# A change to a kernel

A Trainium2 kernel in Tile for eight cores. Each change is traced through the code before it is run; then its result is given, and at the end why.

## The inputs

From the reference program:

~~~python
D_MODEL = 2048
BATCH = 1
SEQ = 512
DEPTH = 1
CHUNK = 64
N_MIXERS = 4
CONV_KERNEL = 31
LN_EPS = 1e-5
RWKV_HEAD_DIM = 64
RWKV_HEADS = D_MODEL // RWKV_HEAD_DIM
DECAY_LORA = 96
AAA_LORA = 96
GATE_LORA = 256
GN_EPS = 64e-5
SHORT_KERNEL = 3
FOX_HEAD_DIM = 128
FOX_HEADS = D_MODEL // FOX_HEAD_DIM
Q_BLOCK = 128
D_FF = 4 * D_MODEL
RMS_EPS = 1e-6
kernel_name = "hybrid_conformer_rwkv7_shortconv_fox_trunk"
~~~

The reference program's inputs, by name, type and shape, before any split over the cores:

~~~text
x: bfloat16 [1, 512, 2048]
norm1_g: bfloat16 [1, 2048]
norm2_g: bfloat16 [1, 2048]
mlp_w1: bfloat16 [1, 2048, 8192]
mlp_w2: bfloat16 [1, 8192, 2048]
cc_w_in: bfloat16 [1, 2048, 4096]
cc_b_in: bfloat16 [1, 4096]
cc_dw: bfloat16 [1, 31, 2048]
cc_dw_b: bfloat16 [1, 2048]
cc_ln_g: bfloat16 [1, 2048]
cc_ln_b: bfloat16 [1, 2048]
cc_w_out: bfloat16 [1, 2048, 2048]
cc_b_out: bfloat16 [1, 2048]
rw_mu: bfloat16 [0, 6, 2048]
rw_w_rkv: bfloat16 [0, 3, 2048, 2048]
rw_w0: bfloat16 [0, 2048]
rw_w1: bfloat16 [0, 2048, 96]
rw_w2: bfloat16 [0, 96, 2048]
rw_a0: bfloat16 [0, 2048]
rw_a1: bfloat16 [0, 2048, 96]
rw_a2: bfloat16 [0, 96, 2048]
rw_g1: bfloat16 [0, 2048, 256]
rw_g2: bfloat16 [0, 256, 2048]
rw_k_k: bfloat16 [0, 2048]
rw_k_a: bfloat16 [0, 2048]
rw_r_k: bfloat16 [0, 32, 64]
rw_gn_g: bfloat16 [0, 2048]
rw_gn_b: bfloat16 [0, 2048]
rw_w_o: bfloat16 [0, 2048, 2048]
sc_w_in: bfloat16 [0, 2048, 6144]
sc_conv_w: bfloat16 [0, 3, 2048]
sc_w_out: bfloat16 [0, 2048, 2048]
fx_w_qkvf: bfloat16 [0, 2048, 6160]
fx_b_f: bfloat16 [0, 16]
fx_w_o: bfloat16 [0, 2048, 2048]
final_g: bfloat16 [2048]
~~~

## The kernel

This version passes the check below.

~~~python
from contextlib import ExitStack
import concourse.bass as bass
from concourse import mybir
BF = mybir.dt.bfloat16
F32 = mybir.dt.float32
ACT = mybir.ActivationFunctionType
ALU = mybir.AluOpType
AX = mybir.AxisListType
ALL = [list(range(8))]
M8 = ("core_a", "core_b", "hbm")
D = 2048
T = 512
KT = 16
KB = 1024
def input_shard_spec():
    return {
        "mlp_w1": (None, None, M8),
        "mlp_w2": (None, None, M8),
        "cc_w_out": (None, None, M8),
        "cc_dw": (None, None, M8),
        "cc_dw_b": (None, M8),
        "cc_ln_g": (None, M8),
        "cc_ln_b": (None, M8),
        "cc_b_out": (None, M8),
        "norm2_g": (None, M8),
        "final_g": (M8,),
    }
def kernel(tc, ins, outs):
    nc = tc.nc
    out = outs[0][0]
    pid = nc.sync.partition_id()
    with ExitStack() as ctx:
        sb = lambda name, bufs=1: ctx.enter_context(tc.sbuf_pool(name=name, bufs=bufs))
        big, ov, w1p, wp, hp, cp, sp = (sb(n) for n in ("big", "ov", "w1p", "wp", "hp", "cp", "sp"))
        pacc = ptp = ctx.enter_context(tc.psum_pool(name="pacc", bufs=6))
        pms = ctx.enter_context(tc.psum_pool(name="pms", bufs=2))
        xs = [big.tile([128, 2, D], BF, name=f"xs{h}", offset=8 * KB * h) for h in range(2)]
        xT = [big.tile([128, KT, 256], BF, name=f"xT{h}", offset=(16 + 8 * h) * KB) for h in range(2)]
        win = [big.tile([128, 4, 512], BF, name=f"win{c}", offset=(32 + 4 * c) * KB) for c in range(4)]
        ust = big.tile([128, 8, 32 + T], BF, name="ust", offset=48 * KB)
        wb = big.tile([128, 64, 32], BF, name="wb", offset=48 * KB + 8704)
        u = big.tile([128, 2, 4 + T], BF, name="u", offset=48 * KB + 12800)
        ctx.enter_context(tc.manual_schedule())
        x = ins["x"][0]
        w_in = ins["cc_w_in"][0].rearrange("(kt p) (i c) -> p kt i c", p=128, i=2)
        pbg = cp.tile([16, 128], BF, name="pbg")
        pb = cp.tile([14, 128], BF, name="pb")
        dwr = cp.tile([31, 256], BF, name="dwr")
        b_in = ins["cc_b_in"][0].rearrange("(i c) -> i c", i=2)
        xd = x.rearrange("(h t p) c -> h p t c", h=2, p=128)
        def load_x(h, i):
            nc.sync.dma_start(out=xs[h][:, :, 1024 * i:1024 * i + 1024], in_=xd[h, :, :, 1024 * i:1024 * i + 1024])
        def load_win(c):
            for i in range(2):
                nc.sync.dma_start(out=win[c][:, :, 256 * i:256 * i + 256], in_=w_in[:, 4 * c:4 * c + 4, i, bass.ds(pid * 256, 256)])
        load_x(0, 0)
        nc.scalar.dma_start(out=pbg[:], in_=ins["norm1_g"][0].rearrange("(k p) -> k p", p=128))
        load_x(0, 1)
        nc.scalar.dma_start(out=dwr[:], in_=ins["cc_dw"][0])
        for c in range(4):
            load_win(c)
        load_x(1, 0)
        load_x(1, 1)
        for i in range(2):
            nc.sync.dma_start(out=pb[10 + 2 * i:12 + 2 * i, :], in_=b_in[i, bass.ds(pid * 256, 256)].rearrange("(k p) -> k p", p=128))
        xo = wp.tile([128, 4, 256], BF, name="xo")
        nc.sync.dma_start(out=xo[:], in_=x[:, bass.ds(pid * 256, 256)].rearrange("(t p) c -> p t c", p=128))
        wout = wp.tile([128, KT, 256], BF, name="wout")
        wod = ins["cc_w_out"][0].rearrange("(kt p) c -> p kt c", p=128)
        for i in range(2):
            nc.sync.dma_start(out=wout[:, 8 * i:8 * i + 8, :], in_=wod[:, 8 * i:8 * i + 8, :])
        w1 = [w1p.tile([128, KT, 256], BF, name=f"w1_{i}", offset=8 * KB * i) for i in range(4)]
        w1d = ins["mlp_w1"][0].rearrange("(kt p) c -> p kt c", p=128)
        w2 = [big.tile([128, 8, 256], BF, name=f"w2_{m}", offset=4 * KB * m) for m in range(8)]
        w2d = ins["mlp_w2"][0].rearrange("(r m p) c -> p r m c", m=8, p=128)
        def load_w1(i, k, gate=True):
            if gate:
                nc.gpsimd.memset(w1[i][0:1, 8 * k, 0:2], 0.0)
            nc.sync.dma_start(out=w1[i][:, 8 * k:8 * k + 8, :], in_=w1d[:, 8 * k:8 * k + 8, 256 * i:256 * i + 256])
        def load_w2(m):
            nc.gpsimd.memset(w2[m][0:1, 0, 0:2], 0.0)
            nc.sync.dma_start(out=w2[m][:], in_=w2d[:, :, m, :])
        gF = cp.tile([128, 256], BF, name="gF")
        warm = cp.tile([128, 1], F32, name="warm")
        nc.vector.memset(warm[:], 0.0)
        nc.scalar.activation(warm[:], warm[:], ACT.Silu)
        ident = cp.tile([128, 128], BF, name="ident")
        identf = cp.tile([128, 128], F32, name="identf")
        for t_ in (ident, identf):
            nc.gpsimd.memset(t_[:], 0.0)
            nc.gpsimd.affine_select(out=t_[:], in_=t_[:], compare_op=ALU.not_equal, fill=1.0, base=0, pattern=[[-1, 128]], channel_multiplier=1)
        mhalf = cp.tile([128, 2], F32, name="mhalf")
        nc.gpsimd.memset(mhalf[:], -0.5)
        rev = cp.tile([31, 32], BF, name="rev")
        nc.gpsimd.memset(rev[:], 0.0)
        nc.gpsimd.affine_select(out=rev[:], in_=rev[:], compare_op=ALU.not_equal, fill=0.5, base=-30, pattern=[[1, 32]], channel_multiplier=1)
        ones = cp.tile([128, 1], BF, name="ones")
        onesf = cp.tile([128, 128], F32, name="onesf")
        nc.gpsimd.memset(ones[:], 1.0)
        nc.gpsimd.memset(onesf[:], 1.0)
        nc.gpsimd.memset(u[:, :, 0:4], 0.0)
        nc.gpsimd.memset(ust[:, :, 0:32], 0.0)
        for i, n in enumerate(["cc_dw_b", "cc_ln_g", "cc_ln_b", "cc_b_out", "norm2_g"]):
            nc.gpsimd.dma_start(out=pb[2 * i:2 * i + 2, :], in_=ins[n][0].rearrange("(k p) -> k p", p=128))
        wps = pms.tile([128, 128], F32, tag="ms", name="wps")
        for i in range(26):
            nc.tensor.matmul(wps[:], lhsT=ident[:], rhs=ident[:], start=True, stop=True)
        gps = pms.tile([128, 16], BF, tag="ms", name="gps")
        nc.tensor.transpose(gps[:], pbg[:], ident[0:16, 0:16])
        parg = cp.tile([128, 16], F32, name="parg")
        nc.vector.tensor_copy(parg[:], gps[:])
        par = cp.tile([128, 14], F32, name="par")
        hbg = cp.tile([128, 2], F32, name="hbg")
        def params():
            pps = pms.tile([128, 14], BF, tag="ms", name="pps")
            nc.tensor.transpose(pps[:], pb[:], ident[0:14, 0:14])
            nc.vector.tensor_copy(par[:], pps[:])
            nc.vector.tensor_scalar(hbg[:], par[:, 12:14], 0.5, None, ALU.mult)
        col = lambda b: (lambda m: par[:, b + m:b + m + 1])
        g1 = lambda kt: parg[:, kt:kt + 1]
        dwb, lng, lnb, bo, g2, bv = col(0), col(2), col(4), col(6), col(8), col(10)
        wc = cp.tile([128, 64], BF, name="wc")
        mask = cp.tile([128, 32], BF, name="mask")
        def taps():
            wcp = pms.tile([128, 8, 8], F32, tag="ms", name="wcp")
            for g in range(8):
                for j in range(4):
                    nc.tensor.matmul(wcp[32 * j:32 * j + 32, g, :], lhsT=dwr[:, 32 * g:32 * g + 32], rhs=rev[:, j::4], start=True, stop=True, tile_position=(0, 32 * j))
            nc.vector.tensor_copy(wc[:], wcp[:].rearrange("p g b -> p (g b)"))
        def block_taps():
            nc.vector.tensor_reduce(out=mask[:], in_=ident[:].rearrange("p (j c) -> p c j", j=4), axis=AX.X, op=ALU.max)
            nc.gpsimd.tensor_tensor(wb[:], wc[:].unsqueeze(2).to_broadcast([128, 64, 32]), mask[:].unsqueeze(1).to_broadcast([128, 64, 32]), ALU.mult)
        ssq = cp.tile([128, 4, 2], F32, name="ssq")
        rstd1 = cp.tile([128, 4], F32, name="rstd1")
        rB = cp.tile([128, T], F32, name="rB")
        def tr_mm(h, c):
            tp = ptp.tile([128, 4, 256], BF, tag="bank", name="tp")
            for k in range(4):
                for t in range(2):
                    nc.tensor.transpose(tp[:, k, t * 128:(t + 1) * 128], xs[h][:, t, (4 * c + k) * 128:(4 * c + k + 1) * 128], ident[:])
            return tp
        def tr_evac(h, c, tp):
            for k in range(4):
                kt = 4 * c + k
                if c % 2 == 0:
                    nc.vector.tensor_scalar(xT[h][:, kt, :], tp[:, k, :], g1(kt), None, ALU.mult)
                else:
                    nc.scalar.activation(xT[h][:, kt, :], tp[:, k, :], ACT.Copy, scale=g1(kt))
        def sumsq_s(h, t, i):
            junk = sp.tile([128, 1024], BF, tag="junk", name="junk")
            nc.scalar.activation(junk[:], xs[h][:, t, 1024 * i:1024 * i + 1024], ACT.Square, accum_out=ssq[:, 2 * h + t, i:i + 1])
        def sumsq_v(h, t, i):
            xv = xs[h][:, t, 1024 * i:1024 * i + 1024]
            junk2 = sp.tile([128, 1024], BF, tag="junk2", name="junk2")
            nc.vector.scalar_tensor_tensor(junk2[:], xv, 1.0, xv, ALU.mult, ALU.mult, accum_out=ssq[:, 2 * h + t, i:i + 1])
        def rstd(h):
            s1 = sp.tile([128, 2], F32, tag="s1", name="s1", bufs=2)
            nc.vector.tensor_reduce(out=s1[:], in_=ssq[:, 2 * h:2 * h + 2, :], axis=AX.X, op=ALU.add)
            nc.vector.tensor_scalar(s1[:], s1[:], 1.0 / D, 1e-6, ALU.mult, ALU.add)
            nc.gpsimd.tensor_tensor(rstd1[:, 2 * h:2 * h + 2], s1[:], mhalf[:], ALU.pow)
        def rstd_rows(h):
            dg = sp.tile([128, 2, 128], F32, tag="dg", name="dg")
            rp = pms.tile([128, 256], F32, tag="ms", name="rp")
            for t in range(2):
                nc.vector.tensor_scalar(dg[:, t, :], identf[:], rstd1[:, 2 * h + t:2 * h + t + 1], None, ALU.mult)
                nc.tensor.matmul(rp[:, t * 128:(t + 1) * 128], lhsT=onesf[:], rhs=dg[:, t, :], start=True, stop=True)
            nc.scalar.copy(rB[:, 256 * h:256 * h + 256], rp[:])
        def glu_pre(h, m, pv, pg):
            r = rB[:, 256 * h:256 * h + 256]
            tg = sp.tile([128, 256], F32, tag="tg", name="tg", bufs=2)
            nc.vector.tensor_tensor(tg[:], pg, r, ALU.mult)
            tv = sp.tile([128, 256], F32, tag="tv", name="tv", bufs=2)
            nc.vector.tensor_tensor(tv[:], pv, r, ALU.mult)
            th = sp.tile([128, 256], F32, tag="th", name="th", bufs=2)
            nc.scalar.activation(th[:], tg[:], ACT.Tanh, bias=hbg[:, m:m + 1], scale=0.5)
            tb = sp.tile([128, 256], F32, tag="tb", name="tb", bufs=2)
            nc.scalar.activation(tb[:], tv[:], ACT.Identity, bias=bv(m))
            return th, tb
        def glu_post(h, m, th, tb):
            nc.vector.scalar_tensor_tensor(u[:, m, 4 + 256 * h:260 + 256 * h], th[:], 1.0, tb[:], ALU.add, ALU.mult)
        def s1_mm(h, m, vg, kt, ps):
            nc.tensor.matmul(ps[:], lhsT=win[kt // 4][:, kt % 4, vg * 256 + m * 128:vg * 256 + (m + 1) * 128], rhs=xT[h][:, kt, :], start=kt == 0, stop=kt == KT - 1)
        def conv_sel(h, m, gb):
            t0 = 256 * h
            sel = ptp.tile([128, 2, 256], F32, tag="bank", name="sel")
            for gg in range(2):
                gi = 2 * gb + gg
                for j in range(4):
                    nc.tensor.matmul(sel[32 * j:32 * j + 32, gg, :], lhsT=ident[:, 32 * gi:32 * gi + 32], rhs=u[:, m, 4 + t0 - j:260 + t0 - j], start=True, stop=True, tile_position=(0, 32 * j))
            return sel
        def conv_sel_evac(h, m, gb, eng, sel):
            t0 = 256 * h
            g0 = 4 * m + 2 * gb
            dst = ust[:, g0:g0 + 2, 32 + t0:288 + t0]
            if eng == "v":
                nc.vector.tensor_copy(dst, sel[:])
            else:
                nc.scalar.copy(dst, sel[:])
        def conv_taps(h, m):
            t0 = 256 * h
            cv = pacc.tile([128, 256], F32, tag="bank", name="cv")
            for b in range(8):
                for gi in range(4):
                    g = 4 * m + gi
                    nc.tensor.matmul(cv[32 * gi:32 * gi + 32, :], lhsT=wb[:, 8 * g + b, :], rhs=ust[:, g, 32 + t0 - 4 * b:288 + t0 - 4 * b], start=b == 0, stop=b == 7, tile_position=(0, 32 * gi))
            return cv
        def conv_evac(m, cv, u2, u2s):
            nc.vector.tensor_scalar(u2[:, m, :], cv[:], dwb(m), None, ALU.add)
            nc.scalar.activation(u2s[:, m, :], cv[:], ACT.Square, bias=dwb(m))
        def conv_stats(h, u2, u2s):
            st = pms.tile([128, 4], F32, tag="ms", name="st")
            for i, src in enumerate((u2, u2s)):
                for t in range(2):
                    for m in range(2):
                        nc.tensor.matmul(st[:, 2 * i + t:2 * i + t + 1], lhsT=src[:, m, t * 128:(t + 1) * 128], rhs=ones[:], start=m == 0, stop=m == 1)
            stm = cp.tile([128, 4], F32, name=f"stm{h}")
            nc.vector.tensor_copy(stm[:], st[:])
            return stm
        def ln_rstd(sta):
            tot = sp.tile([128, 4], F32, tag="tot", name="tot", bufs=2)
            nc.vector.tensor_reduce(out=tot[:], in_=sta[:].rearrange("p r t -> p t r"), axis=AX.X, op=ALU.add)
            mr = sp.tile([128, 4], F32, tag="mr", name="mr", bufs=2)
            var = sp.tile([128, 2], F32, tag="var", name="var", bufs=2)
            nc.vector.tensor_scalar(mr[:, 0:2], tot[:, 0:2], 1.0 / D, None, ALU.mult)
            nc.vector.tensor_tensor(var[:], mr[:, 0:2], mr[:, 0:2], ALU.mult)
            nc.vector.scalar_tensor_tensor(var[:], tot[:, 2:4], 1.0 / D, var[:], ALU.mult, ALU.subtract)
            nc.vector.tensor_scalar(var[:], var[:], 0.0, 1e-5, ALU.max, ALU.add)
            nc.gpsimd.tensor_tensor(mr[:, 2:4], var[:], mhalf[:], ALU.pow)
            return mr
        def ln_rows(mr):
            sm = pms.tile([128, 4, 128], F32, tag="ms", name="sm")
            dgl = sp.tile([128, 4, 128], F32, tag="dgl", name="dgl")
            for i in range(4):
                nc.vector.tensor_scalar(dgl[:, i, :], identf[:], mr[:, i:i + 1], None, ALU.mult)
                nc.tensor.matmul(sm[:, i, :], lhsT=onesf[:], rhs=dgl[:, i, :], start=True, stop=True)
            return sm
        def ln_silu(h, u2, sm, send):
            smv = sm[:].rearrange("p (a t) c -> p a (t c)", a=2)
            d = sp.tile([128, 2, 256], BF, tag="d", name="d")
            nn = sp.tile([128, 2, 256], BF, tag="nn", name="nn")
            for m in range(2):
                smine = cp.tile([128, 256], BF, name=f"smine{h}{m}")
                nc.vector.tensor_tensor(d[:, m, :], u2[:, m, :], smv[:, 0, :], ALU.subtract)
                nc.vector.tensor_tensor(nn[:, m, :], d[:, m, :], smv[:, 1, :], ALU.mult)
                nc.scalar.activation(smine[:], nn[:, m, :], ACT.Silu, bias=lnb(m), scale=lng(m))
                send(m, smine)
        x1t = cp.tile([128, 4, 256], BF, name="x1t")
        def wout_stage(h, sall, send):
            t0 = 256 * h
            x1g = [cp.tile([128, 256], BF, name=f"x1g{h}{mo}") for mo in range(2)]
            x1b = sp.tile([128, 2, 256], BF, tag="x1b", name="x1b")
            ys = []
            for mo in range(2):
                y = pacc.tile([128, 256], F32, tag="bank", name="y")
                for t in range(2):
                    nc.tensor.matmul(y[:, t * 128:(t + 1) * 128], lhsT=xo[:, 2 * h + t, mo * 128:(mo + 1) * 128], rhs=ident[:], start=t == 0, stop=False, skip_group_check=True)
                for i in range(KT):
                    m, r = i // 8, i % 8
                    nc.tensor.matmul(y[:], lhsT=wout[:, 2 * r + m, mo * 128:(mo + 1) * 128], rhs=sall[m][:, r, :], start=False, stop=i == KT - 1, skip_group_check=True)
                nc.vector.tensor_scalar(x1g[mo][:], y[:], bo(mo), g2(mo), ALU.add, ALU.mult)
                send(mo, x1g[mo])
                nc.scalar.activation(x1b[:, mo, :], y[:], ACT.Identity, bias=bo(mo))
            return x1b
        def wout_sq(x1b):
            x1s = sp.tile([128, 2, 256], BF, tag="x1s", name="x1s")
            nc.scalar.activation(x1s[:], x1b[:], ACT.Square)
            return x1s
        def wout_rest(h, x1b, x1s):
            sq = pms.tile([128, 2], F32, tag="ms", name="sq")
            for t in range(2):
                for mo in range(2):
                    nc.tensor.matmul(sq[:, t:t + 1], lhsT=x1s[:, mo, t * 128:(t + 1) * 128], rhs=ones[:], start=mo == 0, stop=mo == 1)
            sqm = cp.tile([128, 2], F32, name=f"sqm{h}")
            nc.vector.tensor_copy(sqm[:], sq[:])
            for t in range(2):
                tp = ptp.tile([128, 256], BF, tag="bank", name="xtp")
                for mo in range(2):
                    nc.tensor.transpose(tp[:, mo * 128:(mo + 1) * 128], x1b[:, mo, t * 128:(t + 1) * 128], ident[:])
                nc.scalar.copy(x1t[:, 2 * h + t, :], tp[:])
            return sqm
        sta = [cp.tile([128, 8, 4], F32, name=f"sta{h}") for h in range(2)]
        sall = [[ov.tile([128, 8, 256], BF, name=f"sall{h}{m}", offset=8 * KB * h + 4 * KB * m) for m in range(2)] for h in range(2)]
        xall = [[wp.tile([128, 8, 256], BF, name=f"xall{h}{mo}") for mo in range(2)] for h in range(2)]
        sqa = [cp.tile([128, 8, 2], F32, name="sqa0"), None]
        rs2 = cp.tile([128, 4], F32, name="rs2")
        hid = [hp.tile([128, 8, 8, 256], BF, name="hid0"), big.tile([128, 8, 8, 256], BF, name="hid1", offset=32 * KB)]
        def mlp1(cc, h, mp, sem, mid=None):
            hm = ov.tile([128, 2, 256], BF, tag="hm", name="hm", bufs=4, offset=0)
            for mi in range(2):
                p = pacc.tile([128, 256], F32, tag="bank", name="h1")
                for i in range(KT):
                    mo, r = i // 8, i % 8
                    nc.tensor.matmul(p[:], lhsT=w1[mp][:, 2 * r + mo, mi * 128:(mi + 1) * 128], rhs=xall[h][mo][:, r, :], start=i == 0, stop=i == KT - 1)
                hr = ov.tile([128, 256], F32, tag="hr", name="hr", bufs=2, offset=4 * KB)
                nc.scalar.activation(hr[:], p[:], ACT.Relu)
                nc.vector.tensor_tensor(hm[:, mi, :], hr[:], p[:], ALU.mult)
                if mi == 0 and mid is not None:
                    mid()
            dst = hid[h][:, :, 2 * mp:2 * mp + 2, :]
            inc = cc.remote_dma_broadcast_einops(dst.rearrange("p r m f -> p r (m f)"), hm[:].rearrange("p m f -> p (m f)"), remote_sem=sem, repeat="R p f -> S p R f")
            cc.wait_inc(sem, inc, acquire=[dst])
        shared = [a[:] for a in (*sta, *sall[0], *sall[1], *xall[0], *xall[1], sqa[0], hid[0])]
        with tc.collective(replica_groups=ALL, shared_outs=shared, sems=16) as cc:
            def ag(i, dst, src, pat="R p f -> S p R f"):
                inc = cc.remote_dma_broadcast_einops(dst, src, remote_sem=cc.sems[i], repeat=pat)
                cc.wait_inc(cc.sems[i], inc, acquire=[dst])
            def send_x(h):
                return lambda mo, x1g: ag(4 + 2 * h + mo, xall[h][mo][:], x1g[:])
            def send_s(h):
                return lambda m, sm: ag(2 * h + m, sall[h][m][:], sm[:])
            def ag_sq(h, sqm):
                ag(8 + h, sqa[h][:], sqm[:])
            def rms2(h):
                s2 = sp.tile([128, 2], F32, tag="s2", name="s2", bufs=2)
                nc.vector.tensor_reduce(out=s2[:], in_=sqa[h][:].rearrange("p r t -> p t r"), axis=AX.X, op=ALU.add)
                nc.vector.tensor_scalar(s2[:], s2[:], 1.0 / D, 1e-6, ALU.mult, ALU.add)
                nc.vector.reciprocal(rs2[:, 2 * h:2 * h + 2], s2[:])
            ps = [[pacc.tile([128, 256], F32, tag="bank", name="s1") for m in range(2)] for vg in range(2)]
            def s1a(c, ms=(0, 1)):
                for m in ms:
                    for kt in range(4 * c, 4 * c + 4):
                        for vg in (1, 0):
                            s1_mm(0, m, vg, kt, ps[vg][m])
            def conv_u(h):
                u2 = sp.tile([128, 2, 256], BF, tag="u2", name="u2", bufs=2)
                u2s = sp.tile([128, 2, 256], BF, tag="u2s", name="u2s")
                return u2, u2s
            tps = [tr_mm(0, c) for c in range(4)]
            for c in range(4):
                tr_evac(0, c, tps[c])
            for t in range(2):
                sumsq_s(0, t, 0)
                sumsq_v(0, t, 1)
            rstd(0)
            taps()
            block_taps()
            s1a(0)
            s1a(1)
            rstd_rows(0)
            params()
            s1a(2)
            s1a(3)
            g0 = glu_pre(0, 0, ps[0][0][:], ps[1][0][:])
            glu_post(0, 0, *g0)
            g0 = glu_pre(0, 1, ps[0][1][:], ps[1][1][:])
            tp0, tp1 = tr_mm(1, 0), tr_mm(1, 1)
            sel = [conv_sel(0, 0, i) for i in range(2)]
            conv_sel_evac(0, 0, 0, "v", sel[0])
            conv_sel_evac(0, 0, 1, "s", sel[1])
            glu_post(0, 1, *g0)
            sel = [conv_sel(0, 1, i) for i in range(2)]
            conv_sel_evac(0, 1, 0, "v", sel[0])
            conv_sel_evac(0, 1, 1, "s", sel[1])
            load_w1(0, 0, False)
            load_w1(0, 1, False)
            u2a, u2s = conv_u(0)
            cv = conv_taps(0, 0)
            conv_evac(0, cv, u2a, u2s)
            cv = conv_taps(0, 1)
            tr_evac(1, 0, tp0)
            tr_evac(1, 1, tp1)
            conv_evac(1, cv, u2a, u2s)
            tp2 = tr_mm(1, 2)
            ag(14, sta[0][:], conv_stats(0, u2a, u2s)[:])
            tp3 = tr_mm(1, 3)
            tr_evac(1, 2, tp2)
            tr_evac(1, 3, tp3)
            load_w1(1, 0)
            load_w1(1, 1)
            for t in range(2):
                sumsq_s(1, t, 0)
            sumsq_s(1, 0, 1)
            sumsq_v(1, 1, 1)
            p2 = [[None] * 2 for _ in range(2)]
            def s1b(m):
                for vg in (1, 0):
                    p2[vg][m] = pacc.tile([128, 256], F32, tag="bank", name="s1")
                    for kt in range(KT):
                        s1_mm(1, m, vg, kt, p2[vg][m])
            mr = ln_rstd(sta[0])
            rstd(1)
            s1b(0)
            sm = ln_rows(mr)
            ln_silu(0, u2a, sm, send_s(0))
            load_w1(2, 0)
            s1b(1)
            rstd_rows(1)
            g0 = glu_pre(1, 0, p2[0][0][:], p2[1][0][:])
            glu_post(1, 0, *g0)
            g0 = glu_pre(1, 1, p2[0][1][:], p2[1][1][:])
            glu_post(1, 1, *g0)
            x1b0 = wout_stage(0, sall[0], send_x(0))
            load_w1(2, 1)
            u2b, u2s = conv_u(1)
            for m in range(2):
                sel = [conv_sel(1, m, i) for i in range(2)]
                conv_sel_evac(1, m, 0, "v", sel[0])
                conv_sel_evac(1, m, 1, "s", sel[1])
            for m in range(2):
                conv_evac(m, conv_taps(1, m), u2b, u2s)
            ag(15, sta[1][:], conv_stats(1, u2b, u2s)[:])
            load_w1(3, 0)
            load_w1(3, 1)
            load_w2(0)
            mr = ln_rstd(sta[1])
            x1s0 = wout_sq(x1b0)
            mlp1(cc, 0, 0, cc.sems[10])
            mlp1(cc, 0, 1, cc.sems[11], lambda: ln_silu(1, u2b, ln_rows(mr), send_s(1)))
            load_w2(1)
            ag_sq(0, wout_rest(0, x1b0, x1s0))
            load_w2(2)
            mlp1(cc, 0, 2, cc.sems[12])
            rms2(0)
            x1b1 = wout_stage(1, sall[1], send_x(1))
            load_w2(3)
            mlp1(cc, 0, 3, cc.sems[13])
            x1s1 = wout_sq(x1b1)
            load_w2(4)
        sqa1 = cp.tile([128, 8, 2], F32, name="sqa1")
        with tc.collective(replica_groups=ALL, shared_outs=[hid[1][:], sqa1[:]], sems=5, stream="mlp") as cc:
            def sq1():
                sqm = wout_rest(1, x1b1, x1s1)
                inc = cc.remote_dma_broadcast_einops(sqa1[:], sqm[:], remote_sem=cc.sems[4], repeat="R p f -> S p R f")
                cc.wait_inc(cc.sems[4], inc, acquire=[sqa1[:]])
            for mp in range(4):
                mlp1(cc, 1, mp, cc.sems[mp], sq1 if mp == 1 else None)
                if mp < 3:
                    load_w2(5 + mp)
        sqa[1] = sqa1
        rms2(1)
        nc.sync.dma_start(out=gF[:], in_=ins["final_g"][:].partition_broadcast(128))
        epsf = cp.tile([128, 1], F32, name="epsf")
        nc.vector.memset(epsf[:], 1e-6)
        def mlp2(tt):
            h, t = tt // 2, tt % 2
            z = pacc.tile([128, 256], F32, tag="bank", name="z")
            i = 0
            for mp in range(4):
                for r in range(8):
                    for mi in range(2):
                        m = 2 * mp + mi
                        nc.tensor.matmul(z[:], lhsT=hid[h][:, r, m, t * 128:(t + 1) * 128], rhs=w2[m][:, r, :], start=i == 0, stop=i == 63)
                        i += 1
            return z
        def finish_z(tt, z):
            x2 = ov.tile([128, 256], F32, tag="x2", name="x2", bufs=2, offset=8 * KB)
            nc.vector.scalar_tensor_tensor(x2[:], z[:], rs2[:, tt:tt + 1], x1t[:, tt, :], ALU.mult, ALU.add)
            pk = ov.tile([128, 129], F32, tag="pk", name="pk", bufs=2, offset=10 * KB)
            junk = ov.tile([128, 256], BF, tag="junk3", name="junk3", bufs=2, offset=12 * KB)
            nc.scalar.activation(junk[:], x2[:], ACT.Square, accum_out=pk[:, 128:129])
            nc.vector.tensor_tensor(pk[:, 0:128].bitcast(BF), x2[:], gF[:], ALU.mult)
            return pk
        fin = [w1p.tile([128, 8, 129], F32, name=f"fin{t}", offset=4128 * t) for t in range(4)]
        with tc.collective(replica_groups=ALL, shared_outs=[f[:] for f in fin], sems=4, stream="fin") as cc:
            def send_z(tt, z):
                pk = finish_z(tt, z)
                f = fin[tt]
                inc = cc.remote_dma_broadcast_einops(f[:], pk[:], remote_sem=cc.sems[tt], repeat="R p f -> S p R f")
                cc.wait_inc(cc.sems[tt], inc, acquire=[f[:]])
            def last(tt):
                f = fin[tt]
                s3 = sp.tile([128, 1], F32, tag="s3", name="s3", bufs=2)
                nc.vector.tensor_reduce(out=s3[:], in_=f[:, :, 128:129].rearrange("p r o -> p (r o)"), axis=AX.X, op=ALU.add)
                nc.scalar.activation(s3[:], s3[:], ACT.Sqrt, bias=epsf[:], scale=1.0 / D)
                nc.vector.reciprocal(s3[:], s3[:])
                ot = w1p.tile([128, 8, 256], BF, tag="ot", name="ot", bufs=2, offset=16896)
                nc.vector.tensor_scalar(ot[:, 0:4, :], f[:, 0:4, 0:128].bitcast(BF), s3[:], None, ALU.mult)
                nc.scalar.activation(ot[:, 4:8, :], f[:, 4:8, 0:128].bitcast(BF), ACT.Copy, scale=s3[:])
                od = out[tt * 128:(tt + 1) * 128, :].rearrange("p (r f) -> p r f", r=8)
                nc.sync.dma_start(out=od[:, 0:4, :], in_=ot[:, 0:4, :])
                nc.sync.dma_start(out=od[:, 4:8, :], in_=ot[:, 4:8, :])
            z = mlp2(0)
            for tt in range(4):
                send_z(tt, z)
                if tt < 3:
                    z = mlp2(tt + 1)
                last(tt)
~~~

## The check

Each version is built for the chip and then run in the instruction-level simulator with its race detector on. The run must end, and the outputs must be finite and agree with the reference within bounds. A version can fail by a data race, a semaphore race, a deadlock, NaN or inf, wrong values, a read of memory that it has not written, or a refusal by the build. The simulator fills memory that was never written with NaN and refuses most reads of bytes that still belong to an earlier tile. Tile gives a tile its slot at its first write; tiles of one tag take their slots in the order in which the code first writes them, while other ready work may be reordered; a deadlock over slots is found when the kernel is built.

## Change 1, to the kernel above

~~~diff
--- before.py
+++ after.py
@@ -57,12 +57,12 @@
         nc.scalar.dma_start(out=pbg[:], in_=ins["norm1_g"][0].rearrange("(k p) -> k p", p=128))
         load_x(0, 1)
         nc.scalar.dma_start(out=dwr[:], in_=ins["cc_dw"][0])
+        for i in range(2):
+            nc.sync.dma_start(out=pb[10 + 2 * i:12 + 2 * i, :], in_=b_in[i, bass.ds(pid * 256, 256)].rearrange("(k p) -> k p", p=128))
         for c in range(4):
             load_win(c)
         load_x(1, 0)
         load_x(1, 1)
-        for i in range(2):
-            nc.sync.dma_start(out=pb[10 + 2 * i:12 + 2 * i, :], in_=b_in[i, bass.ds(pid * 256, 256)].rearrange("(k p) -> k p", p=128))
         xo = wp.tile([128, 4, 256], BF, name="xo")
         nc.sync.dma_start(out=xo[:], in_=x[:, bass.ds(pid * 256, 256)].rearrange("(t p) c -> p t c", p=128))
         wout = wp.tile([128, KT, 256], BF, name="wout")
@@ -334,35 +334,33 @@
             rstd(0)
             taps()
             block_taps()
+            params()
             s1a(0)
             s1a(1)
+            s1a(2)
             rstd_rows(0)
-            params()
-            s1a(2)
             s1a(3)
             g0 = glu_pre(0, 0, ps[0][0][:], ps[1][0][:])
+            g1_ = glu_pre(0, 1, ps[0][1][:], ps[1][1][:])
             glu_post(0, 0, *g0)
-            g0 = glu_pre(0, 1, ps[0][1][:], ps[1][1][:])
-            tp0, tp1 = tr_mm(1, 0), tr_mm(1, 1)
+            glu_post(0, 1, *g1_)
+            tpb = [tr_mm(1, c) for c in range(3)]
             sel = [conv_sel(0, 0, i) for i in range(2)]
             conv_sel_evac(0, 0, 0, "v", sel[0])
             conv_sel_evac(0, 0, 1, "s", sel[1])
-            glu_post(0, 1, *g0)
             sel = [conv_sel(0, 1, i) for i in range(2)]
             conv_sel_evac(0, 1, 0, "v", sel[0])
             conv_sel_evac(0, 1, 1, "s", sel[1])
             load_w1(0, 0, False)
             load_w1(0, 1, False)
             u2a, u2s = conv_u(0)
-            cv = conv_taps(0, 0)
-            conv_evac(0, cv, u2a, u2s)
-            cv = conv_taps(0, 1)
-            tr_evac(1, 0, tp0)
-            tr_evac(1, 1, tp1)
-            conv_evac(1, cv, u2a, u2s)
-            tp2 = tr_mm(1, 2)
+            tr_evac(1, 0, tpb[0])
+            tr_evac(1, 1, tpb[1])
+            conv_evac(0, conv_taps(0, 0), u2a, u2s)
+            conv_evac(1, conv_taps(0, 1), u2a, u2s)
+            tp2 = tpb[2]
+            tp3 = tr_mm(1, 3)
             ag(14, sta[0][:], conv_stats(0, u2a, u2s)[:])
-            tp3 = tr_mm(1, 3)
             tr_evac(1, 2, tp2)
             tr_evac(1, 3, tp3)
             load_w1(1, 0)
@@ -370,7 +368,7 @@
             for t in range(2):
                 sumsq_s(1, t, 0)
             sumsq_s(1, 0, 1)
-            sumsq_v(1, 1, 1)
+            sumsq_s(1, 1, 1)
             p2 = [[None] * 2 for _ in range(2)]
             def s1b(m):
                 for vg in (1, 0):
@@ -378,9 +376,9 @@
                     for kt in range(KT):
                         s1_mm(1, m, vg, kt, p2[vg][m])
             mr = ln_rstd(sta[0])
-            rstd(1)
             s1b(0)
             sm = ln_rows(mr)
+            rstd(1)
             ln_silu(0, u2a, sm, send_s(0))
             load_w1(2, 0)
             s1b(1)
~~~

### Trace

1. Hunks in order.
 (a) The two `pb[10..13]` loads of `b_in` move on the sync queue to before `load_win`.
 (b) `params()` moves before `s1a(0)`, so the `ms` order becomes wcp, pps, rp. `rstd_rows(0)` moves after `s1a(2)`.
 (c) Both `glu_pre` calls come before both `glu_post` calls (tags tg, tv, th, tb). Three `tr_mm(1, c)` are issued before the first `conv_sel` (tag `bank`, 6 slots).
 (d) `tr_evac(1,0)` and `tr_evac(1,1)` move before the first `conv_taps`. `tr_mm(1,3)` moves before `conv_stats`.
 (e) `sumsq_v(1,1,1)` becomes `sumsq_s(1,1,1)` (tag junk, `ssq[:,3,1]`).
 (f) `rstd(1)` moves behind `ln_rows(mr)`.

2. Hunk (a). The loads write rows 10-11 (i=0) and 12-13 (i=1) of `pb`. The five gpsimd loads write rows 0-1 up to 8-9. All 14 rows have one writer each, with no overlap. `pb` is allocated and `b_in` defined above the new place, and `pid` is set at the top. The reader is `nc.tensor.transpose(gps...` for `pbg`, and for `pb` only the transpose in `params()`. Both loads precede it in the code, so Tile makes it wait for seven DMAs. The Trainium skill says that DMA completion is not FIFO per issuing engine; the semaphore waits that Tile generates for the RAW dependency supply the order here, not the queue.

3. Hunk (b): can the earlier `params()` block TensorE in a cycle? The transpose into `pps` waits for `pb` and for an `ms` slot. The first writes of this tag run wps, gps, wcp, pps, rp, over two slots. wps is freed after its 26 matmuls, so wcp can take that slot. gps is freed by `nc.vector.tensor_copy(parg[:], gps[:])`, so pps can take that one. rp needs wcp freed by `tensor_copy(wc[:], ...)` or pps freed by `tensor_copy(par[:], pps[:])`, both earlier on VectorE than the `dg` writes of `rstd_rows(0)`. The loads feeding `pb` wait on no compute of another engine. The wait can only delay `s1a(0)`; it closes no cycle.

4. Readers of `par` and `hbg`. `hbg` is written from `par[:, 12:14]` in `params()`. Its first reader is `ACT.Tanh, bias=hbg[:, m:m + 1]` in `glu_pre`, later. `bv(m)` reads `par[:, 10+m]`, rows 10-11 of `pb`, which are the i=0 half (value bias), while `hbg` takes the i=1 half (gate). The meaning is unchanged.

5. `rstd_rows(0)` after `s1a(2)`. It reads `rstd1[:, 0:2]`, written by gpsimd in `rstd(0)`, earlier. It writes `rB[:, 0:256]`, first read in `glu_pre(0,0)`, later. Its matmuls fall between those of `s1a(2)` and `s1a(3)`, while the four `ps` accumulation groups are open. Does its `start=True` clear their bits? The zero region is one 2 KiB bank. rp lives in `pms` and `ps` in `pacc`, with PSUM tiles padded to a bank, so they are different banks. The previous code also put it between `s1a(1)` and `s1a(2)`, but it is the bank separation that settles this.

6. Hunk (c), glu tags. Each call of `glu_pre` allocates one tg, tv, th and tb, each `bufs=2`. After `glu_pre(0,0)` and `glu_pre(0,1)` exactly two th and two tb are live; `glu_post(0,0)` and `glu_post(0,1)` read them. The next allocation, `glu_pre(1,0)`, comes after both posts on VectorE. Two slots suffice. The values also pair correctly: `*g0` goes to m=0 and `*g1_` to m=1. `g1_` does not shadow the lambda `g1`, which `tr_evac` still uses.

7. `bank` slots, the main suspicion. Does holding tpb[0..2] through two rounds of `conv_sel` exhaust six slots? The four `tps` take four; `ps` takes two free ones and two freed by `tr_evac(0, ...)`. At `tr_mm(1,0)`: four `ps` plus tpb0 and tpb1 make six. tpb2 needs a `ps` slot. `ps[0][0]` and `ps[1][0]` are read by `nc.vector.tensor_tensor(tg..., tv...)` in `glu_pre(0,0)`, the other two in `glu_pre(0,1)`. These VectorE reads need only s1a, rB, and free tg/tv slots, all earlier than tpb2 on TensorE. Four slots come free and tpb2 takes one.

8. Continuing: tpb 3, first sel pair 2, total 5. The second pair: sel2 takes the sixth slot, and sel3 needs a sel of the first pair evacuated by `conv_sel_evac(0,0,0,"v")` or `(0,0,1,"s")`. Neither needs anything behind sel3: the first pair reads `u[:,0]`, from `glu_post(0,0)`. Then `glu_post(0,1)` feeds the second pair. This closes if slots come from the free pool. A fixed rotation would have put the old code's cv onto a slot of tp0, whose evacuation stood behind `conv_evac(0, cv, ...)` on VectorE; that passing code would have stuck, so a rotation is excluded.

9. Hunk (d). `tr_evac(1,0)` runs on VectorE, `tr_evac(1,1)` on ScalarE, both behind the sel evacuations and before `conv_evac(0)`; they free tpb0 and tpb1. cv0, cv1 and tp3 follow with tpb2 still live: 4 plus any unfinished sel, whose evacuations stand earlier. `conv_stats` on TensorE waits for u2a and u2s, produced after cv1; `tr_mm(1,3)` before it waits only for `xs[1]` and a slot. `tr_evac(1,2)` and `tr_evac(1,3)` come before `s1b(0)`, which reads `xT[1]` for all 16 kt. Four calls cover kt 0-3, 4-7, 8-11, 12-15. No index is lost. Each bank has its own tile, so no collision between engines arises beyond what Tile serializes.

10. Conv data. `conv_sel(0,1)` reads `u[:,1,4-j:260-j]`, written by `glu_post(0,1)`, now earlier still; columns 0-3 are memset. The j shift for h=1 reads the tail of h=0, still written before. `conv_taps` reads `wb`, `ust`; unchanged.

11. Hunk (e). `sumsq_s(1,1,1)` reads `xs[1][:,1,1024:2048]` and accumulates to `ssq[:,3,1]`, the same cell as `sumsq_v`. The junk tag has one slot; all writers are ScalarE with nobody reading, so each reuse waits on an earlier instruction of the same engine. The four cells of h=1, (2,0), (3,0), (2,1), (3,1), are all written. bf16 junk with an F32 `accum_out` is the form already used at h=0.

12. Hunk (f). `rstd(1)` writes `rstd1[:,2:4]`; the only reader is `rstd_rows(1)`, after `s1b(1)`. The s1 tag has two slots and is used twice. On gpsimd its `pow` now follows the `pow` of `ln_rstd`, as before, and precedes the memset of `load_w1(2,0)`. On VectorE it sits behind the `dgl` writes, which wait on `mr`; those need `sta[0]` from peers. No peer's contribution to `sta[0]` waits for `rstd(1)`, so no cross-core cycle forms. sm and rp share two `ms` slots: st is freed by `stm`, so sm and the later rp fit.

13. Collective and late overlays: the `ag(14)` semaphore and destination are unchanged, and each core issues the same sequence. `w2[2]` over `xs[1]` is first written after the ScalarE Square, whose release Tile tracks.

14. Weighing. No fault was found. The riskiest new access is tpb2 and the second sel pair in six `bank` slots; the tg and tv multiplies of both `glu_pre` calls, before `tr_mm(1,2)`, free the `ps` banks, and the evacuations of the first sel pair, before the second pair, close it. The forecast is a pass, with a slot deadlock as the residual risk.

Verdict before the run: it passes the check (chance of passing: 91 in 100).

### Result

The version passed the check.

## Why change 1 passed

A near version read memory that it had not written, or went out of bounds:

~~~text
concourse.bass_interp.WorkerFailure: Worker process crashed during simulation: 1 (exit code 1), 2 (exit code 1), 3 (exit code 1), 4 (exit code 1), 5 (exit code 1), 6 (exit code 1), 7 (exit code 1), 8 (exit code 1)
Worker 1 raised ValueError: pb_137: access pattern [[256, 2], [1, 256]] at element offset 1280, with 2-byte elements, spans bytes [0, 512) of each partition, counted from the tensor's first byte there, but the tensor's bytes there are [0, 256). On trn2 a run past the end does not wrap into the next partition: it lands on whatever is allocated after the tensor in the same one. Keep the access inside the tensor, or allocate one tensor that covers the whole range
[cut]
~~~

From that version to this one:

~~~diff
--- before.py
+++ after.py
@@ -58,5 +58,6 @@
         load_x(0, 1)
         nc.scalar.dma_start(out=dwr[:], in_=ins["cc_dw"][0])
-        nc.sync.dma_start(out=pb[10:14, :].rearrange("(i k) p -> i k p", k=2), in_=b_in[:, bass.ds(pid * 256, 256)].rearrange("i (k p) -> i k p", p=128))
+        for i in range(2):
+            nc.sync.dma_start(out=pb[10 + 2 * i:12 + 2 * i, :], in_=b_in[i, bass.ds(pid * 256, 256)].rearrange("(k p) -> k p", p=128))
         for c in range(4):
             load_win(c)
~~~

The place that breaks most easily is the moved load of `b_in` into `pb`. Its destination is four partitions, rows 10 to 13, each 128 bf16 elements, 256 bytes. The near version wrote all of them in one DMA through `pb[10:14, :].rearrange("(i k) p -> i k p", k=2)`. The message gives the resulting pattern as `[[256, 2], [1, 256]]` at element offset 1280: row 10, a count of two at a step of two rows, then a 256-element run. That run spans bytes [0, 512) of a partition whose tensor bytes are [0, 256). The Trainium skill's page "DMA: Bandwidth & Descriptors" states the rule for the SBUF side of a DMA: the partition comes from dim 0 alone, and later dims run along the same partition.

This version keeps `for i in range(2):` with `out=pb[10 + 2 * i:12 + 2 * i, :]`: each destination steps one row in dim 0 and runs 128 elements inside it. Rows 10-11 and 12-13 are thus both written before `params()` reads `pb`.

The other exposed place, the six `bank` slots, holds because both `glu_pre` calls, which read all four `ps` banks, stand before `tpb = [tr_mm(1, c) for c in range(3)]`, and the evacuations of the first sel pair before the second pair.

The trace in hindsight. The forecast was right. Step 2 treated the load that broke in the near version, but it settled only rows, writers and order and never said that each destination stays inside its 256-byte row. Steps 6 to 9 closed the slot risk.

Step 13 is right in "first written after the ScalarE Square": `load_w2` begins with `nc.gpsimd.memset(w2[m][0:1, 0, 0:2], 0.0)`, which stands after the Square in the code but on another engine; the tracked dependency on `xs[1]`, not position, gives the order. The step names that release.

Step 8 rested partly on inference from the passing code about slot rotation. The pass settles its residual doubt of a slot deadlock for the build; chip behaviour was not run.

To carry over. When a small load into several SBUF partitions is moved or merged, check that only dim 0 of the destination steps partitions and that every later dim stays inside the row's bytes.
